# A change to a kernel

A Trainium2 kernel in raw Bass. Each change is traced through the code before it is run; then its result is given, and at the end why.

## The inputs

From the reference program:

~~~python
D_MODEL = 1024
BATCH = 1
SEQ = 512
DEPTH = 1
MIX_WIDTH = D_MODEL
MLSTM_WIDTH = MIX_WIDTH // 2
ATTN_WIDTH = MIX_WIDTH - MLSTM_WIDTH
MLSTM_HEADS = 4
MLSTM_HEAD_DIM = MLSTM_WIDTH // MLSTM_HEADS
MLSTM_QKV_BLOCK = 4
MLSTM_CONV = 5
MLSTM_CHUNK = 64
ATTN_HEAD_DIM = 64
ATTN_HEADS = ATTN_WIDTH // ATTN_HEAD_DIM
DILATED_PATTERNS = ((128, 1), (512, 4), (2048, 16))
ATTN_BLOCK = 64
REL_BUCKETS = 32
REL_MAX_DIST = 1024
N_EXPERTS = 16
EC_CAPACITY_FACTOR = 2
D_FF_EXPERT = 2 * D_MODEL
NORM_EPS = 1e-6
N_MOD = 6
PROJ_WIDTHS = (MLSTM_WIDTH, MLSTM_WIDTH, MLSTM_HEADS, MLSTM_HEADS, MLSTM_HEADS, MLSTM_HEADS,
               ATTN_WIDTH, ATTN_WIDTH, ATTN_WIDTH)
PROJ_TOTAL = sum(PROJ_WIDTHS)
DEPTH_2 = 2
N_META = 16
CHUNK = 128
PAD = (-N_META) % CHUNK
RET_HEADS = 4
RET_DK = 48
RET_DV = 96
RET_QK = RET_HEADS * RET_DK
RET_W = RET_HEADS * RET_DV
POOL_WINDOWS = (2, 4, 8, 16)
POOL_GROUP = 64
POOL_W = len(POOL_WINDOWS) * POOL_GROUP
FOX_HEADS = 6
FOX_DH = 64
def setup_inputs(seed=0):
    out = dict(first_inputs(seed))
    for name, value in second_inputs(seed + 1).items():
        if name != "x":
            out[name + "_2"] = value
    return out
def setup_inputs(seed=0):
    import zlib
    import numpy as np
    out = dict(_drawn_inputs(seed))
    spreads = {}
    factors = {'b_ada': 2.781,
     'norm1_g': 7.167,
     'conv_b': 5.921,
     'b_igate': 8.0,
     'mlstm_norm_g': 8.0,
     'mlstm_skip': 8.0,
     'q_norm_g': 8.0,
     'k_norm_g': 8.0,
     'rel_bias': 4.047,
     'norm2_g': 7.776,
     'b_router': 8.0,
     'ln_emb_g_2': 5.21,
     'ln_emb_b_2': 5.007,
     'ret_gn_g_2': 8.0,
     'ln1_g_2': 3.84,
     'ln1_b_2': 3.758,
     'ln2_g_2': 4.111,
     'ln2_b_2': 3.891}
    for name, (base, spread) in spreads.items():
        noise = np.random.default_rng([zlib.crc32(name.encode()), seed]).standard_normal(out[name].shape)
        drawn = base * np.exp(spread * noise) if base else spread * noise
        out[name] = jnp.asarray(drawn.astype(out[name].dtype))
    for name, factor in factors.items():
        out[name] = (out[name] * factor).astype(out[name].dtype)
    return out
~~~

## The kernel

This version passes the check below. Parts that the changes do not touch are left out, as marked.

~~~python
import math
from contextlib import ExitStack
import numpy as np
import concourse.bass as bass
from concourse import mybir
F32 = mybir.dt.float32
FR = mybir.dt.float32r
ALU = mybir.AluOpType
ACT = mybir.ActivationFunctionType
AX_X = mybir.AxisListType.X
P = 128
S = 512
D = 1024
KC = D // P
TT = S // P
SLOT = 4096
NSLOT = 6
MH, MD = 4, 128
AH, AD = 8, 64
TAPS = 5
NE, CAP, DFE = 16, 64, 2048
EPS1 = 1e-6
ROW_ADA, ROW_N1, ROW_C, ROW_N2, ROW_CW, ROW_CB, ROW_MG, ROW_SK, ROW_QG, ROW_KG = 0, 48, 56, 64, 72, 92, 96, 100, 104, 105
FIRST = 64
ROWS_A = 106
GROUP = 37
ROWS_B = 16 + 2 * GROUP
DIFFS = 2 * S - 1
ARENA = 24800
META = 16
L2 = S + META
LAYERS = 2
RH, RK, RV = 4, 48, 96
FH, FD = 6, 64
# ... lines 35 to 56 left out
    def count(self, stage, i=None):
        return self.start + (self.first[stage] + (self.size[stage] if i is None else i + 1))
# ... lines 59 to 63 left out
    def take(self, eng, banks, filled, stage, i):
        n = self.first[stage] + i
        eng.wait_ge(filled, self.start + (n + 1))
        return banks[(n + (self.start if self.base else 0)) % len(banks)]
def program(nc, a, out):
    with ExitStack() as ctx:
        def sb(name, shape):
            return ctx.enter_context(nc.sbuf_tensor(name, shape, F32))
        def sem(name):
            return ctx.enter_context(nc.semaphore(name))
        vpsum = ctx.enter_context(nc.psum_tensor("vpsum", [P, 4, 512], F32))
        apsum = ctx.enter_context(nc.psum_tensor("apsum", [P, 4, 512], F32))
        vbank = [vpsum[:, i, :] for i in range(4)]
        abank = [apsum[:, i, :] for i in range(4)]
        with ExitStack() as names:
            ring = names.enter_context(nc.sbuf_tensor("ring", [P, NSLOT, SLOT], F32))
            arena = names.enter_context(nc.sbuf_tensor("arena", [P, ARENA], F32))
        with ExitStack() as names:
            ring_r = names.enter_context(nc.sbuf_tensor("ring_r", [P, NSLOT, SLOT], F32))
            first_r = names.enter_context(nc.sbuf_tensor("first_r", [P, KC * S], F32))
# ... lines 84 to 92 left out
        def region(start, n, pattern, **kw):
            return arena[:, start:start + n].rearrange(pattern, **kw)
        R0 = 0
        xtok = region(R0, TT * D, "p (t d) -> p t d", t=TT)
        hT = region(R0, KC * S, "p (c t) -> p c t", c=KC)
        yT = region(R0, KC * S, "p (c t) -> p c t", c=KC)
        R1 = R0 + 4096
        xm = region(R1, MH * (S + 4), "p (c t) -> p c t", c=MH)
        htok = region(R1, TT * S, "p (t c) -> p t c", t=TT)
        R2 = R1 + MH * (S + 4)
        sigo = region(R2, MH * S, "p (c t) -> p c t", c=MH)
        R3 = R2 + MH * S
        xT = region(R3, KC * S, "p (c t) -> p c t", c=KC)
        sq = region(R3 + 4096, KC * S, "p (c t) -> p c t", c=KC)
# ... lines 107 to 132 stand in the diff
            return W[:, d, start:start + width]
        shared = sb("shared", [P, 2176])
        def share(start, n, pattern=None, rows=P, **kw):
            part = shared[0:rows, start:start + n]
            return part.rearrange(pattern, **kw) if pattern else part
        head_ones, flip = share(0, P), share(128, P)
        rowsA, rowsB = share(256, P, rows=ROWS_A), share(384, P, rows=ROWS_B)
# ... lines 140 to 151 left out
        ident = sb("ident", [P, P])
        ones = sb("ones", [P, P])
        colsA = sb("colsA", [P, ROWS_A])
# ... lines 155 to 161 left out
        wraw = sb("wraw", [P, 3, MH, 4])
        bmask = sb("bmask", [P, 32])
        qg8 = sb("qg8", [P, 1])
        ast = sb("ast", [P, 4, 4])
        hst = sb("hst", [P, 3, 16])
        den = sb("den", [P, 2, 2])
        bvec_d = nc.dram_tensor("bvec_d", (AH, DIFFS), F32, kind="Internal").ap()
        x_d = nc.dram_tensor("x_d", (P, KC * S), F32, kind="Internal").ap()
        btab = arena[0:33, R3 + 6144 + 1024:R3 + 6144 + 1024 + DIFFS]
        bvec = arena[0:AH, R3 + 6144 + 0:R3 + 6144 + DIFFS]
        bval = sb("bval", [33, AH])
        def mod_stages(lo, hi):
            return [st for i in range(lo, hi) for st in [(f"modrow{i}", 1), (f"modcol{i}", 1)]]
        def first_mods():
            return [(name, 1) for name in ("modrow0", "modrow1", "modcol0", "modrow2", "modcol1", "modrow3", "modcol2", "modcol3")]
# ... lines 177 to 199 stand in the diff
        loaded = [sem(f"loaded{i}") for i in range(NSLOT)]
        mod_used = sem("mod_used")
        vecA_in, vecB_in, x_in, gate_in, wraw_in, bias_in = sem("vecA_in"), sem("vecB_in"), sem("x_in"), sem("gate_in"), sem("wraw_in"), sem("bias_in")
        pool_const, dve_const = sem("pool_const"), sem("dve_const")
        dve_step, act_step = sem("dve_step"), sem("act_step")
# ... lines 205 to 213 stand in the diff
        h_high, h_low1, in_high, in_low = sem("h_high"), sem("h_low1"), sem("in_high"), sem("in_low")
        h_used, qk_scaled, h_normed, wgate_in, wgate_done, h2_scaled = sem("h_used"), sem("qk_scaled"), sem("h_normed"), sem("wgate_in"), sem("wgate_done"), sem("h2_scaled")
        wgate_rows = arena[:, 24336:24336 + KC * 16].rearrange("p (c n) -> p c n", c=KC)
        y_high, y_low, out_high, out_low = sem("y_high"), sem("y_low"), sem("out_high"), sem("out_low")
# ... lines 218 to 222 left out
        def row_used(i):
            return v_filled, V.count(f"modrow{i}")
        q_used, k_used, v_used = (v_filled, V.count("aqT")), (v_filled, V.count("akT")), (a_filled, A.count(f"av{TT - 1}"))
        xm_used, o_used = (v_filled, V.count("xm")), (a_filled, A.count("sigo"))
# ... lines 227 to 229 left out
        SLOT_OF = {name: place % NSLOT for name, place, _ in LOADS}
# ... lines 231 to 243 left out
        f_hi, f_lo = chunks(ring_r[:, 3, :]), chunks(first_r[:, :])
        y_hi = chunks(ring_r[:, 0, :])
# ... lines 246 to 301 left out
        EXPERT = D * DFE
# ... lines 303 to 369 left out
        FOX = [(pr, i) for pr in range(FP) for i in (TT, 0, 1, 2, 3)]
# ... lines 371 to 410 left out
        def unit_part(l, n, high, of=wring_r):
            words = unit_rows(n) * sum(cols for _, _, cols, _ in UNITS[n])
            return of[:, unit_slot(l, n), HALF2 * high:HALF2 * high + words]
        def unit_view(l, n, high, of=wring_r):
# ... lines 415 to 441 left out
        def _(sp):
# ... lines 443 to 467 left out
            def layer_unit(l, n):
                slot, at = unit_slot(l, n), 0
# ... lines 470 to 478 left out
                rows = unit_rows(n)
# ... lines 480 to 494 left out
        def _(pool):
# ... lines 496 to 503 left out
            pool.affine_select(out=bmask[:], in_=bmask[:], compare_op=ALU.is_ge, fill=0.0,
                               base=0, pattern=[[-4, 32]], channel_multiplier=1).then_inc(pool_const, 1)
            pool.wait_ge(pool_const, 6)
            pool.affine_select(out=bmask[:], in_=bmask[:], compare_op=ALU.is_ge, fill=0.0,
                               base=3, pattern=[[4, 32]], channel_multiplier=-1).then_inc(pool_const, 1)
            for i, nm in enumerate(("w_q_blk", "w_k_blk", "w_v_blk")):
                pool.dma_start(wraw[:, i, :, :], a[nm][0].rearrange("(h g) i j -> (g i) h j", h=MH)).then_inc(wraw_in, 16)
# ... lines 511 to 514 left out
                    for d in range(2):
                        pool.tensor_copy(wgate[:, :, k, 32 * q + 4 * d:32 * q + 4 * d + 4], wgate_rows[:, :, 8 * d + 4 * k:8 * d + 4 * k + 4]).then_inc(wgate_done, 1)
            def input_low(i):
# ... lines 518 to 537 stand in the diff
                if h % 4 < 2:
                    pool.wait_ge(loaded[at], 16 * NTH[f"out{i}"])
                    pool.wait_ge(*OUT_HIGH_FREE[i])
                    pool.tensor_copy(high.bitcast(FR), src).then_inc(out_high, 1)
# ... lines 542 to 548 stand in the diff
                    if jt < TT - 1:
                        pool.wait_ge(factor_done, 2 * ((TT - 1) * (u // TT) + jt) + d + 1)
                    else:
                        pool.wait_ge(a_freed, A.count(f"rows{u // TT}", d))
                    diagonal = E[:, u % 2, d, jt * P:jt * P + P]
# ... lines 554 to 581 left out
            def link(ins):
                steps[0] += 1
                ins.then_inc(pool_step, 1)
                pool.wait_ge(pool_step, steps[0])
            for l in range(LAYERS):
                for g in range(4):
                    r = 64 * (g % 2)
                    offset = l * (4 * 64 * 64) + g * 64 * 64
# ... lines 590 to 605 left out
                low, high, full = slice(0, 64), slice(64, 128), slice(0, 128)
# ... lines 607 to 624 left out
        def _(act):
# ... lines 626 to 635 left out
            def take(stage, i=0):
                return A.take(act, abank, a_filled, stage, i)
# ... lines 638 to 645 left out
            def input_high(i):
                at = SLOT_OF[f"in{i}"]
# ... lines 648 to 694 left out
            for t in range(TT):
                act.activation(av[:, t, :], take(f"av{t}")[:, :], ACT.Copy).then_inc(a_freed, 1)
# ... lines 697 to 702 left out
            for c in range(MH):
                act.activation(sigo[:, c, :], take("sigo", c)[:, :], ACT.Sigmoid).then_inc(a_freed, 1)
            act.wait_ge(m_done, 2)
# ... lines 706 to 728 stand in the diff
                               scale=1.0 if c < MH else 1.0 / math.sqrt(MD)).then_inc(a_freed, 1)
            act.wait_ge(gneg_done, 1)
            steps = 2
            for h in range(MH):
                for jt in range(TT):
                    u = h * TT + jt
                    for d in range(2):
                        b = take(f"rows{h}", d)
                        if u >= 2 and d == 0:
                            act.wait_ge(weight_done, u - 1)
                        elif u >= 2:
                            act.wait_ge(v_freed, V.count(f"score{(u - 2) // TT}", (u - 2) % TT))
                        lo, hi = (jt * P, S) if d == 0 else (0, jt * P + P)
                        r = 36 * d + h
                        diag = slice(jt * P, jt * P + P)
                        act.activation(E[:, u % 2, d, diag], b[:, diag], ACT.Relu, scale=-1.0,
                                       bias=gneg[:, jt, r:r + 1]).then_inc(act_step, 1)
# ... lines 746 to 753 left out
            for h in range(MH):
                for t in range(TT):
# ... lines 756 to 759 left out
                    act.activation(rms1[:, n % 4 * P:n % 4 * P + P], htok[:, t, h * P:h * P + P], ACT.Square,
                                   accum_out=hst[:, 0, 4 * h + t:4 * h + t + 1]).then_inc(hsq_done, 1)
# ... lines 762 to 777 left out
            def token_rows(i):
                b = take("h2tok", i)
                rows = h2tok[:, i // 2, :].rearrange("p (c q) -> p q c", c=KC)[:, 64 * (i % 2):64 * (i % 2) + 64, :]
# ... lines 781 to 844 left out
            for l in range(LAYERS):
                VLl, ALl = VL.layer(l), AL.layer(l)
                def take(stage, i=0):
                    return ALl.take(act, apair, a_filled, stage, i)
# ... lines 849 to 918 left out
                def heads_out(pr):
                    act.wait_ge(fo_filled, FP * l + pr + 1)
                    act.activation(mix_hi[:, 5 + pr, 0:S].bitcast(FR), abank[3][:, :], ACT.Copy).then_inc(m_high, 1)
                    act.wait_ge(turnM_filled, (FU + 1) * (FP * l + pr + 1))
                    act.activation(mix_hi[:, 5 + pr, S:L2].bitcast(FR), abank[2][:, 2 * P:2 * P + META], ACT.Copy).then_inc(m_high, 1)
                for u, (pr, i) in enumerate(FOX):
# ... lines 925 to 929 left out
                    for e in range(2):
                        act.wait_ge(v_freed, VLl.count(f"fs{u}", e))
                        x = flog[0:n, u % 2, e, 0:w]
                        act.activation(x, x, ACT.Exp, bias=ast[0:n, 2 * (u % 2) + e, 0:1], scale=-1.0,
                                       accum_out=ast[0:n, 2 * (u % 2) + e, 2:3]).then_inc(fprob_done, 1)
# ... lines 935 to 970 left out
        def _(dve):
            steps = [0]
            def link(ins):
                steps[0] += 1
                ins.then_inc(dve_step, 1)
                dve.wait_ge(dve_step, steps[0])
            def take(stage, i=0):
                return V.take(dve, vbank, v_filled, stage, i)
# ... lines 979 to 987 left out
            dve.memset(xm[:, :, 0:2], 0.0).then_inc(dve_const, 1)
            dve.memset(xm[:, :, S + 2:S + 4], 0.0).then_inc(dve_const, 1)
            for c in range(KC):
                dve.tensor_copy(xT[:, c, :], take("xT", c)[:, :]).then_inc(v_freed, 1)
            dve.tensor_copy(colsA[:, 0:FIRST], take("colsA")[:, 0:FIRST]).then_inc(v_freed, 1)
            dve.wait_ge(silu_c, 1)
            dve.tensor_copy(cs32[:], cs[:].rearrange("p (c o) -> p c o", o=1).broadcast_to([P, KC, 32])).then_inc(cs_ready, 1)
# ... lines 995 to 1001 stand in the diff
                dve.tensor_tensor(mod[:, f], take(f"modcol{i}")[:, 0:4], colsA[:, f], ALU.add).then_inc(v_freed, 1)
            def modulation(lo, hi):
                for i in range(lo, hi):
                    mod_row(i)
                    mod_col(i)
            dve.wait_ge(a_freed, A.count("ms1"))
            link(dve.reciprocal(rms1[:], rms1[:]))
# ... lines 1009 to 1022 left out
            def stream_low(c):
                dve.wait_ge(h_high, c + 1)
                dve.wait_ge(h_used, c + 1)
                dve.tensor_tensor(f_lo[:, c, :].bitcast(FR), hT[:, c, :], f_hi[:, c, :], ALU.subtract).then_inc(h_low1, 1)
            for c in range(KC):
                dve.tensor_scalar(hT[:, c, :], hT[:, c, :], g1s[:, c:c + 1], mod[:, c:c + 1], ALU.mult, ALU.add).then_inc(h_done, 1)
                if c >= 1:
                    stream_low(c - 1)
            dve.wait_ge(gate_in, 16 * 4)
            for k in range(2):
                dve.tensor_scalar(gates[0:40, k, :], take("gates", k)[0:40, :], bgate[:, k:k + 1], None, ALU.add).then_inc(v_freed, 1)
# ... lines 1034 to 1047 stand in the diff
            dve.memset(gates[0:40, 4, :], 0.0)
            dve.memset(negM[:], 0.0)
            link(dve.memset(gates[0:40, 2, :], 1.0))
            for q, way in ((0, 1), (32, -1)):
                rows = slice(q, q + 8)
                Bc = gates[rows, 4, ::way]
                link(dve.tensor_tensor_scan(Bc, gates[rows, 2, ::way], gates[rows, 1, ::way], 0.0, ALU.mult, ALU.add))
            for q, way in ((0, 1), (32, -1)):
                rows = slice(q, q + 8)
                link(dve.tensor_tensor(gates[rows, 3, :], gates[rows, 0, :], gates[rows, 4, :], ALU.subtract))
# ... lines 1058 to 1064 stand in the diff
                x_ = (aq if c < 4 else ak)[:, c % 4, :]
                g_ = qg8[:, 0:1] if c < 4 else colsA[:, ROW_KG:ROW_KG + 1]
                dve.scalar_tensor_tensor(x_, x_, g_, asq[:, c % 4, :], ALU.mult, ALU.mult).then_inc(qk_scaled, 1)
                if c >= 4:
# ... lines 1069 to 1133 stand in the diff
                for jt in range(TT):
                    u = h * TT + jt
                    b = take(f"score{h}", jt)
                    for d in range(2):
                        dve.wait_ge(factor_cut, 2 * u + d + 1)
                        lo, hi = (jt * P, S) if d == 0 else (0, jt * P + P)
                        dve.tensor_tensor(Wt(d, jt), b[:, lo:hi], E[:, u % 2, d, lo:hi], ALU.mult)\
                           .then_inc(weight_done if d == 0 else v_freed, 1)
                for t in range(TT):
# ... lines 1143 to 1150 left out
                    link(dve.reciprocal(den[:, 1, :], den[:, 0, :]))
                    dve.tensor_scalar(hn, vpsum[:, k, 0:MD], den[:, 1, 0:1], None, ALU.mult).then_inc(v_freed, 1)
                    dve.wait_ge(v_freed, V.count(f"hout{h}", 2 * t))
                    dve.scalar_tensor_tensor(hn, vpsum[:, k + 1, 0:MD], den[:, 1, 1:2], hn, ALU.mult, ALU.add).then_inc(v_freed, 1)
                    dve.wait_ge(v_freed, V.count(f"hout{h}", 2 * t + 1))
            dve.wait_ge(hrms_done, 1)
            link(dve.reciprocal(hst[:, 2, :], hst[:, 1, :]))
            for h in range(MH):
                for t in range(TT):
# ... lines 1160 to 1171 stand in the diff
                if h >= 1:
                    output_low(h - 1)
            output_low(MH - 1)
            dve.wait_ge(xre_in, 16)
            for c in range(KC):
                dve.scalar_tensor_tensor(x2[:, c, :], take("mix", c)[:, :], mod[:, 16 + c:17 + c], xre[:, c, :],
                                         ALU.mult, ALU.add).then_inc(v_freed, 1)
            link(dve.scalar_tensor_tensor(g2s[:], mod[:, 32:40], 1.0, colsA[:, ROW_N2:ROW_N2 + 8], ALU.add, ALU.mult))
            dve.wait_ge(a_freed, A.count("ms2"))
# ... lines 1181 to 1293 left out
                def take(stage, i=0):
                    return VLl.take(dve, vpair, v_filled, stage, i)
# ... lines 1296 to 1363 left out
                def heads_out(pr):
                    dve.wait_ge(m_high, MIXES * l + 5 + 2 * pr + 1)
                    dve.tensor_tensor(mix_lo[:, 5 + pr, 0:S].bitcast(FR), abank[3][:, :], mix_hi[:, 5 + pr, 0:S], ALU.subtract).then_inc(fo_freed, 1)
                    dve.wait_ge(m_high, MIXES * l + 5 + 2 * pr + 2)
                    dve.tensor_tensor(mix_lo[:, 5 + pr, S:L2].bitcast(FR), abank[2][:, 2 * P:2 * P + META], mix_hi[:, 5 + pr, S:L2], ALU.subtract).then_inc(turnM_freed, 1)
# ... lines 1369 to 1431 left out
        def _(pe):
            def vclaim(stage, i=0):
                return V.claim(pe, vbank, v_freed, stage, i)
            def aclaim(stage, i=0):
                return A.claim(pe, abank, a_freed, stage, i)
# ... lines 1437 to 1448 left out
            def mod_row(i):
                w = weights(f"ada{i}")
                b = vclaim(f"modrow{i}")
                for c in range(KC):
                    q = 32 * (c % 4)
                    last = pe.matmul(b[q:q + 32, :], cs32[:, c, :], w[:, c, :], start=c < 4, stop=c >= 4)
                last.then_inc(v_filled, 1)
            def mod_col(i):
                b = vclaim(f"modcol{i}")
                pe.wait_ge(v_freed, V.count(f"modrow{i}"))
                for j in range(4):
                    last = pe.matmul(b[:, j:j + 1], mod_buffer(i)[:, j * P:j * P + P], inv32[:], start=True, stop=True)
                last.then_inc(v_filled, 1)
# ... lines 1462 to 1520 left out
            for i in range(3):
                lo, hi = 400 * i, min(400 * i + 400, DIFFS)
# ... lines 1523 to 1536 left out
            for m in range(MH):
                mod_row(4 + m)
                dense(aclaim("sigo", m), w, stream, m, a_filled)
                mod_col(4 + m)
            pe.wait_ge(m_done, 2)
            pe.wait_ge(expm_done, 1)
            for i in range(2):
                b = vclaim("gcol", i)
# ... lines 1545 to 1598 stand in the diff
                    r = 36 * d + h
                    pe.matmul(b[:, :], ident[0:40, r:r + 1].broadcast_to([40, P]), negM[:], start=True, stop=True).then_inc(a_filled, 1)
                for jt in range(TT):
                    b = vclaim(f"score{h}", jt)
                    if jt == 0:
                        pe.wait_ge(a_freed, A.count("qkm"))
                    pe.matmul(b[:, :], km[:, h, jt * P:jt * P + P], qm[:, h, :], start=True, stop=True).then_inc(v_filled, 1)
                for t in range(TT):
                    for d in range(2):
# ... lines 1608 to 1613 left out
                        for jt in tiles:
                            at = (t - jt if d == 0 else t) * P
# ... lines 1616 to 1781 left out
                def vclaim(stage, i=0):
                    return VLl.claim(pe, vpair, v_freed, stage, i)
                def aclaim(stage, i=0):
                    return ALl.claim(pe, apair, a_freed, stage, i)
# ... lines 1786 to 2019 left out
    count = sum(((n % dil == 0) & (n // dil <= win // (2 * dil))).astype(np.int64) for win, dil in ((128, 1), (512, 4), (2048, 16)))
# ... lines 2021 to 2060 left out
~~~

## The check

Each version is built for the chip and then run in the instruction-level simulator with its race detector on. The run must end, and the outputs must be finite and agree with the reference within bounds. A version can fail by a data race, a semaphore race, a deadlock, NaN or inf, wrong values, a read of memory that it has not written, or a refusal by the build. The simulator fills memory that was never written with NaN and refuses most reads of bytes that still belong to an earlier tile.

## Change 1, to the kernel above

~~~diff
--- before.py
+++ after.py
@@ -107,26 +107,23 @@
         aq = region(R3, 4 * S, "p (c t) -> p c t", c=4)
         ak = region(R3 + 2048, 4 * S, "p (c t) -> p c t", c=4)
         av = region(R3 + 4096, 4 * S, "p (t c) -> p t c", t=TT)
-        atok = region(R3 + 6144, TT * S, "p (t c) -> p t c", t=TT)
         R4 = R3 + 8192
-        toep = region(R4, 2 * 896, "p (a x) -> p a x", a=2)
+        bias = region(R3 + 6144, 2 * 2 * 896, "p (a e x) -> p a e x", a=2, e=2)
+        weight = region(R3 + 9744, 2 * 2 * S, "p (a e x) -> p a e x", a=2, e=2)
+        weightT = region(R3 + 11792, 2 * 2 * S, "p (a e x) -> p a e x", a=2, e=2)
         asq = region(R4, 4 * S, "p (c t) -> p c t", c=4)
-        qz = region(R4 + 1792, 2 * S, "p (a x) -> p a x", a=2)
-        logit = region(R4 + 2816, 2 * S, "p (a x) -> p a x", a=2)
-        prob = region(R4 + 3840, 2 * S, "p (a x) -> p a x", a=2)
-        probT = region(R4 + 4864, 2 * S, "p (a x) -> p a x", a=2)
         gates = region(R4 + 2816, 5 * S, "p (k t) -> p k t", k=5)
         R5 = R4 + 5888
-        hankel = region(R5, 1024, "p (a x) -> p a x", a=1)
         modr = region(R5, 1024, "p (a x) -> p a x", a=2)
-        xc = region(R3, MH * S, "p (c t) -> p c t", c=MH)
+        xc = [region(at, S, "p t -> p t") for at in (R3 + 13840, R3 + 14352, R0 + 1024, R0 + 1536)]
+        tap = region(R0, S, "p t -> p t")
         qm = region(R3 + 2048, MH * S, "p (c t) -> p c t", c=MH)
         km = region(R3 + 4096, MH * S, "p (c t) -> p c t", c=MH)
         vm = region(R3 + 6144, TT * MH * 129, "p (t h d) -> p t h d", t=TT, h=MH)
-        wbd = region(R3 + 8208, 3 * MH * P, "p (i h d) -> p i h d", i=3, h=MH)
+        wbd = [region(at, MH * P, "p (h d) -> p h d", h=MH) for at in (R3 + 8208, R3 + 8720, R0 + 512)]
         W = region(R3 + 9744, 2 * 1280, "p (d x) -> p d x", d=2)
-        E = region(R3 + 12304, 2 * 2 * S, "p (a d t) -> p a d t", a=2, d=2)
-        assert R3 + 14352 <= R5 + 1024 <= ARENA
+        E = region(R3, 2 * 2 * S, "p (a d t) -> p a d t", a=2, d=2)
+        assert R3 + 14864 <= R5 + 1024 <= ARENA
         def Wt(d, jt):
             start, width = (sum(S - P * j for j in range(jt)), S - P * jt) if d == 0 else \
                            (sum(P * (j + 1) for j in range(jt)), P * (jt + 1))
@@ -177,23 +174,21 @@
         def attention_stages():
             for u in range(AU + 2):
                 if u < AU:
-                    if u % TT == 0:
-                        yield f"toep{u // TT}", 2
-                    yield f"logits{u}", 1
-                if u >= 2:
-                    yield f"aout{u - 2}", 1
+                    yield f"logits{u}", 2
                 if u in MOD_ROW_AT:
                     yield f"modrow{MOD_ROW_AT[u]}", 1
                 if u - 1 in MOD_ROW_AT:
                     yield f"modcol{MOD_ROW_AT[u - 1]}", 1
-        AU = AH * TT
-        MOD_ROW_AT = {1 + 4 * k: 8 + k for k in range(4)}
+        PAIRS = AH // 2
+        AU = PAIRS * TT
+        MOD_ROW_AT = {0: 11, 3: 8, 4: 9, 6: 10}
+        MOD_PREV = {11: 7, 8: 11, 9: 8, 10: 9}
         V = Plan([("xT", KC), ("colsA", 1)] + first_mods() + [("gates", 2), ("aqT", 4), ("akT", 4), ("colsA2", 1), ("colsB", 1), ("bvec", 3),
                   ("xm", MH)] + mod_stages(4, 8) + [("gcol", 2)] + list(attention_stages())
                  + [("vm", TT)] + [st for h in range(MH) for st in [(f"score{h}", TT), (f"hout{h}", 2 * TT)]]
                  + [("ymT", MH), ("mix", KC), ("route", TT), ("affE", 1), ("rankE", 1)])
         A = Plan([("ms1p", 1), ("ms1", 1)] + [st for t in range(TT) for st in [(f"av{t}", 1), (f"ss{t}", 1)]] + [(f"ss{c}", 1) for c in range(4, 8)]
-                 + [("sigo", MH), ("probT", AU), ("yaT", 4), ("qkm", 2 * MH)] + [(f"rows{h}", 2) for h in range(MH)]
+                 + [("sigo", MH), ("qkm", 2 * MH)] + [(f"rows{h}", 2) for h in range(MH)]
                  + [("ms2p", 1), ("ms2", 1), ("h2tok", 2 * TT)])
         v_filled, v_freed = sem("v_filled"), sem("v_freed")
         a_filled, a_freed = sem("a_filled"), sem("a_freed")
@@ -205,9 +200,12 @@
         silu_c, cs_ready, sq_done, h_done, x_stored = sem("silu_c"), sem("cs_ready"), sem("sq_done"), sem("h_done"), sem("x_stored")
         conv_done, xc_done, wbd_done = sem("conv_done"), sem("xc_done"), sem("wbd_done")
         logf_part, m_done, expm_done = sem("logf_part"), sem("m_done"), sem("expm_done")
-        asq_done, qk_normed, gneg_done = sem("asq_done"), sem("qk_normed"), sem("gneg_done")
-        bvec_out, hankel_in, hankel_used = sem("bvec_out"), sem("hankel_in"), sem("hankel_used")
-        qz_done, logits_done, prob_done = sem("qz_done"), sem("logits_done"), sem("prob_done")
+        asq_done, gneg_done = sem("asq_done"), sem("gneg_done")
+        bvec_out, bias_tiles = sem("bvec_out"), sem("bias_tiles")
+        exp_done, prob_done = sem("exp_done"), sem("prob_done")
+        turn_full, turn_read = (sem("turn_full0"), sem("turn_full1")), (sem("turn_read0"), sem("turn_read1"))
+        pair_out, ya_high, ya_low = sem("pair_out"), sem("ya_high"), sem("ya_low")
+        tap_step, late_conv, wbd_v = sem("tap_step"), sem("late_conv"), sem("wbd_v")
         factor_done, factor_cut, weight_done = sem("factor_done"), sem("factor_cut"), sem("weight_done")
         hsq_done, hrms_done, hnorm_done, ym_done = sem("hsq_done"), sem("hrms_done"), sem("hnorm_done"), sem("ym_done")
         out_sem = sem("out_sem")
@@ -518,20 +516,37 @@
                 pool.wait_ge(in_high, i + 1)
                 k = SLOT_OF[f"in{i}"]
                 pool.tensor_tensor(ring_r[:, k, :].bitcast(FR), ring[:, k, :], ring_r[:, HIGH_SLOT[i], :], ALU.subtract).then_inc(in_low, 1)
-            def load_hankel(h):
-                pool.dma_start(hankel[:, 0, 0:896], bass.AP(bvec_d.tensor, bvec_d.offset + h * DIFFS, [[1, P], [1, 896]])).then_inc(hankel_in, 16)
+            def load_bias(pr):
+                pool.dma_start(bias[:, pr % 2, :, :], bass.AP(bvec_d.tensor, bvec_d.offset + 2 * pr * DIFFS, [[1, P], [DIFFS, 2], [1, 896]])).then_inc(bias_tiles, 16)
             for i in (Q_W, K_W, V_W):
                 input_low(i)
             pool.wait_ge(v_freed, V.count("bvec"))
             pool.dma_start(bvec_d, bvec).then_inc(bvec_out, 16)
             pool.wait_ge(bvec_out, 16)
-            load_hankel(0)
+            load_bias(0)
             input_low(XM_W)
             input_low(O_W)
-            for h in range(AH):
-                if h >= 1:
-                    pool.wait_ge(v_filled, V.count(f"toep{h - 1}"))
-                    load_hankel(h)
+            pool.wait_ge(qk_scaled, 8)
+            load_bias(1)
+            pool.wait_ge(*o_used)
+            pool.wait_ge(v_freed, V.count("xm"))
+            taps = [0]
+            def linked(ins):
+                taps[0] += 1
+                ins.then_inc(tap_step, 1)
+                pool.wait_ge(tap_step, taps[0])
+            for c in (2, 3):
+                linked(pool.tensor_scalar(xc[c], xm[:, c, 0:S], colsA[:, ROW_CW + c:ROW_CW + c + 1],
+                                          colsA[:, ROW_CB + c:ROW_CB + c + 1], ALU.mult, ALU.add))
+                for w in range(1, TAPS):
+                    r = ROW_CW + 4 * w + c
+                    linked(pool.tensor_scalar(tap, xm[:, c, w:w + S], colsA[:, r:r + 1], None, ALU.mult))
+                    added = pool.tensor_tensor(xc[c], xc[c], tap, ALU.add)
+                    if w < TAPS - 1:
+                        linked(added)
+                added.then_inc(late_conv, 1)
+                pool.wait_ge(late_conv, c - 1)
+            def output_part(h):
                 i, k = h // 4, h % 2
                 at, words = SLOT_OF[f"out{i}"], slice(2048 * k, 2048 * k + 2048)
                 src, high, low = ring[:, at, words], ring_r[:, OUT_HIGH_SLOT[i], words], ring_r[:, at, words]
@@ -542,7 +557,15 @@
                 else:
                     pool.wait_ge(out_high, 2 * i + 2)
                     pool.tensor_tensor(low.bitcast(FR), src, high, ALU.subtract).then_inc(out_low, 1)
-                pool.wait_ge(hankel_in, 16 * (h + 1))
+            pool.wait_ge(v_freed, V.count(f"logits{TT - 1}"))
+            load_bias(2)
+            for h in range(4):
+                output_part(h)
+            pool.wait_ge(v_freed, V.count(f"logits{2 * TT - 1}"))
+            load_bias(3)
+            for h in range(4, 8):
+                output_part(h)
+            pool.wait_ge(bias_tiles, 16 * PAIRS)
             for u in range(MH * TT):
                 jt = u % TT
                 for d, way in ((0, 1), (1, -1)):
@@ -706,23 +729,23 @@
             act.activation(gates[0:40, 4, :], gates[0:40, 4, :], ACT.Exp, scale=-1.0).then_inc(expm_done, 1)
             for u in range(AU + 1):
                 if u < AU:
-                    act.wait_ge(logits_done, u + 1)
-                    if u >= 2:
-                        act.wait_ge(a_filled, A.count("probT", u - 2))
-                    act.activation(prob[:, u % 2, :], logit[:, u % 2, :], ACT.Exp, bias=ast[:, u % 4, 1:2],
-                                   accum_out=ast[:, u % 4, 2:3]).then_inc(prob_done, 1)
+                    for e in range(2):
+                        act.wait_ge(v_freed, V.count(f"logits{u}", e))
+                        x, at = weight[:, u % 2, e, :], 2 * (u % 2) + e
+                        act.activation(x, x, ACT.Exp, bias=ast[:, at, 0:1], scale=-1.0, accum_out=ast[:, at, 2:3]).then_inc(exp_done, 1)
                 if u >= 1:
                     v = u - 1
-                    b = take("probT", v)
                     if v >= 2:
-                        act.wait_ge(v_filled, V.count(f"aout{v - 2}"))
-                    act.activation(probT[:, v % 2, :], b[:, :], ACT.Copy).then_inc(a_freed, 1)
-            for c in range(4):
-                b = take("yaT", c)
-                act.activation(y_hi[:, 4 + c, :].bitcast(FR), b[:, :], ACT.Copy).then_inc(y_high, 1)
+                        act.wait_ge(pair_out, v - 1)
+                    for e in range(2):
+                        act.wait_ge(turn_full[e], v + 1)
+                        act.activation(weightT[:, v % 2, e, :], abank[e][:, :], ACT.Copy).then_inc(turn_read[e], 1)
             for c in range(MH):
-                act.wait_ge(conv_done, c + 1)
-                act.activation(xc[:, c, :], xc[:, c, :], ACT.Silu).then_inc(xc_done, 1)
+                if c < 2:
+                    act.wait_ge(conv_done, c + 1)
+                else:
+                    act.wait_ge(late_conv, c - 1)
+                act.activation(xc[c], xc[c], ACT.Silu).then_inc(xc_done, 1)
             for c in range(2 * MH):
                 b = take("qkm", c)
                 act.activation((qm if c < MH else km)[:, c % MH, :], b[:, :], ACT.Copy,
@@ -995,7 +1018,7 @@
             def mod_row(i):
                 b = take(f"modrow{i}")
                 if i >= 2:
-                    dve.wait_ge(v_filled, V.count(f"modcol{i - 2 if i < 4 else i - 1}"))
+                    dve.wait_ge(v_filled, V.count(f"modcol{i - 2 if i < 4 else MOD_PREV.get(i, i - 1)}"))
                 dve.tensor_copy(mod_buffer(i), b[:, :]).then_inc(v_freed, 1)
             def mod_col(i):
                 f = slice(4 * i, 4 * i + 4)
@@ -1034,14 +1057,14 @@
             stream_low(KC - 1)
             dve.wait_ge(x_stored, 16)
             for c in range(4):
-                dve.tensor_copy(aq[:, c, :], take("aqT", c)[:, :]).then_inc(v_freed, 1)
+                dve.tensor_copy(aq[:, c, ::-1], take("aqT", c)[:, :]).then_inc(v_freed, 1)
             for c in range(4):
                 dve.tensor_copy(ak[:, c, :], take("akT", c)[:, :]).then_inc(v_freed, 1)
             dve.tensor_copy(colsA[:, FIRST:ROWS_A], take("colsA2")[:, FIRST:ROWS_A]).then_inc(v_freed, 1)
             dve.tensor_copy(colsB[:], take("colsB")[:, 0:ROWS_B]).then_inc(v_freed, 1)
             for i in range(3):
                 lo, hi = 400 * i, min(400 * i + 400, DIFFS)
-                dve.tensor_copy(bvec[:, lo:hi], take("bvec", i)[0:AH, 0:hi - lo]).then_inc(v_freed, 1)
+                dve.tensor_scalar(bvec[:, lo:hi], take("bvec", i)[0:AH, 0:hi - lo], -1.0, None, ALU.mult).then_inc(v_freed, 1)
             dve.wait_ge(logf_part, 1)
             link(dve.scalar_tensor_tensor(gates[0:40, 1, :], gates[0:40, 1, :], 0.0, gates[0:40, 2, :], ALU.min, ALU.subtract))
             dve.memset(gates[0:40, 3, :], 0.0)
@@ -1058,7 +1081,7 @@
                 link(dve.tensor_tensor_scan(negM[rows, ::way], gates[rows, 3, ::way], gates[rows, 3, ::way], 0.0, ALU.max, ALU.max))
                 link(dve.tensor_tensor(gates[rows, 4, :], gates[rows, 4, :], negM[rows, :], ALU.add))
                 dve.tensor_scalar(negM[rows, :], negM[rows, :], -1.0, None, ALU.mult).then_inc(m_done, 1)
-            link(dve.tensor_scalar(qg8[:], colsA[:, ROW_QG:ROW_QG + 1], 1.0 / math.sqrt(AD), None, ALU.mult))
+            link(dve.tensor_scalar(qg8[:], colsA[:, ROW_QG:ROW_QG + 1], -1.0 / math.sqrt(AD), None, ALU.mult))
             for c in range(8):
                 dve.wait_ge(a_freed, A.count(f"ss{c}"))
                 link(dve.reciprocal(asq[:, c % 4, :], asq[:, c % 4, :]))
@@ -1069,65 +1092,75 @@
                     dve.tensor_copy(xm[:, c - 4, 2:S + 2], take("xm", c - 4)[:, :]).then_inc(v_freed, 1)
                 if c == 7:
                     dve.wait_ge(qk_scaled, 8)
-            modulation(4, 8)
+            def early_conv(c):
+                link(dve.tensor_scalar(xc[c], xm[:, c, 0:S], colsA[:, ROW_CW + c:ROW_CW + c + 1],
+                                       colsA[:, ROW_CB + c:ROW_CB + c + 1], ALU.mult, ALU.add))
+                for w in range(1, TAPS):
+                    r = ROW_CW + 4 * w + c
+                    added = dve.scalar_tensor_tensor(xc[c], xm[:, c, w:w + S], colsA[:, r:r + 1], xc[c], ALU.mult, ALU.add)
+                    if w < TAPS - 1:
+                        link(added)
+                added.then_inc(conv_done, 1)
+            dve.wait_ge(v_freed, V.count("xm"))
+            for i in range(4, 8):
+                mod_row(i)
+                if i < 6:
+                    early_conv(i - 4)
+                mod_col(i)
             for i in range(2):
                 dve.tensor_copy(gcol[:, TT * i:TT * i + TT, :], take("gcol", i)[:, 0:160].rearrange("p (k r) -> p k r", r=40)).then_inc(v_freed, 1)
             dve.wait_ge(v_freed, V.count("gcol"))
             dve.tensor_scalar(gneg[:], gcol[:, 0:TT, :], -1.0, None, ALU.mult).then_inc(gneg_done, 1)
-            dve.memset(qz, 0.0).then_inc(qk_normed, 1)
-            dve.wait_ge(qk_normed, 1)
-            dve.wait_ge(bvec_out, 16)
-            for u in range(AU + 2):
+            dve.wait_ge(wraw_in, 48)
+            dve.wait_ge(pool_const, 7)
+            def block_diagonal(i, done):
+                for h in range(MH):
+                    dve.tensor_tensor(wbd[i][:, h, :].rearrange("p (g j) -> p g j", j=4),
+                                      wraw[:, i, h:h + 1, :].broadcast_to([P, 32, 4]),
+                                      bmask[:].rearrange("p (g o) -> p g o", o=1).broadcast_to([P, 32, 4]),
+                                      ALU.mult).then_inc(done, 1)
+            def normalised(u):
+                dve.wait_ge(exp_done, 2 * u + 2)
+                at = 2 * (u % 2)
+                link(dve.reciprocal(ast[:, at:at + 2, 3], ast[:, at:at + 2, 2]))
+                for e in range(2):
+                    x = weight[:, u % 2, e, :]
+                    dve.tensor_scalar(x, x, ast[:, at + e, 3:4], None, ALU.mult).then_inc(prob_done, 1)
+            def heads_out(pr):
+                dve.wait_ge(pair_out, TT * (pr + 1))
+                if pr == 0:
+                    dve.wait_ge(*row_used(10))
+                high = y_hi[:, 4 + pr, ::-1]
+                dve.tensor_copy(high.bitcast(FR), abank[2 + pr % 2][:, :]).then_inc(ya_high, 1)
+                dve.wait_ge(ya_high, pr + 1)
+                dve.tensor_tensor(f_lo[:, 4 + pr, ::-1].bitcast(FR), abank[2 + pr % 2][:, :], high, ALU.subtract).then_inc(ya_low, 1)
+            for u in range(AU + 1):
                 if u < AU:
-                    h, qt = divmod(u, TT)
+                    pr, qt = divmod(u, TT)
                     if qt == 0:
-                        if h >= 2:
-                            dve.wait_ge(v_filled, V.count(f"logits{u - TT - 1}"))
-                        rows = slice(AD * (h % 2), AD * (h % 2) + AD)
-                        dve.tensor_copy(qz[rows, h % 2, :], aq[rows, h // 2, :]).then_inc(qz_done, 1)
-                        for i in range(2):
-                            dve.tensor_copy(toep[:, h % 2, 448 * i:448 * i + 448], take(f"toep{h}", i)[:, 0:448]).then_inc(v_freed, 1)
-                        dve.wait_ge(v_freed, V.count(f"toep{h}"))
-                    b = take(f"logits{u}")
-                    if u >= 2:
-                        dve.wait_ge(prob_done, u - 1)
-                    off = 384 - P * qt
-                    dve.tensor_tensor_reduce(out=logit[:, u % 2, :], in0=b[:, :], in1=toep[:, h % 2, off:off + S], scale=1.0,
-                                             scalar=-3e38, op0=ALU.add, op1=ALU.max,
-                                             accum_out=ast[:, u % 4, 0:1]).then_inc(v_freed, 1)
-                    dve.wait_ge(v_freed, V.count(f"logits{u}"))
-                    dve.tensor_scalar(ast[:, u % 4, 1:2], ast[:, u % 4, 0:1], -1.0, None, ALU.mult).then_inc(logits_done, 1)
-                if u >= 2:
-                    v = u - 2
-                    h, qt = divmod(v, TT)
-                    link(dve.reciprocal(ast[:, v % 4, 3:4], ast[:, v % 4, 2:3]))
-                    b = take(f"aout{v}")
-                    dve.tensor_scalar(atok[:, qt, AD * h:AD * h + AD], b[:, 0:AD], ast[:, v % 4, 3:4], None, ALU.mult).then_inc(v_freed, 1)
+                        dve.wait_ge(bias_tiles, 16 * (pr + 1))
+                    for e in range(2):
+                        if u >= 2:
+                            dve.wait_ge(turn_full[e], u - 1)
+                        dve.tensor_tensor_reduce(out=weight[:, u % 2, e, :], in0=take(f"logits{u}", e)[:, :], in1=bias[:, pr % 2, e, P * qt:P * qt + S],
+                                                 scale=1.0, scalar=3e38, op0=ALU.add, op1=ALU.min,
+                                                 accum_out=ast[:, 2 * (u % 2) + e, 0:1]).then_inc(v_freed, 1)
+                if u >= 1:
+                    normalised(u - 1)
                 if u in MOD_ROW_AT:
                     mod_row(MOD_ROW_AT[u])
                 if u - 1 in MOD_ROW_AT:
                     mod_col(MOD_ROW_AT[u - 1])
-            for c in range(4):
-                dve.wait_ge(y_high, c + 1)
-                dve.tensor_tensor(f_lo[:, 4 + c, :].bitcast(FR), A.take(dve, abank, a_filled, "yaT", c)[:, :], y_hi[:, 4 + c, :], ALU.subtract).then_inc(a_freed, 1)
-            for c in range(MH):
-                link(dve.tensor_scalar(xc[:, c, :], xm[:, c, 0:S], colsA[:, ROW_CW + c:ROW_CW + c + 1],
-                                       colsA[:, ROW_CB + c:ROW_CB + c + 1], ALU.mult, ALU.add))
-                for w in range(1, TAPS):
-                    r = ROW_CW + 4 * w + c
-                    tap = dve.scalar_tensor_tensor(xc[:, c, :], xm[:, c, w:w + S], colsA[:, r:r + 1], xc[:, c, :], ALU.mult, ALU.add)
-                    if w < TAPS - 1:
-                        link(tap)
-                tap.then_inc(conv_done, 1)
-            dve.wait_ge(wraw_in, 48)
-            dve.wait_ge(pool_const, 7)
-            for i in range(3):
-                for h in range(MH):
-                    dve.tensor_tensor(wbd[:, i, h, :].rearrange("p (g j) -> p g j", j=4),
-                                      wraw[:, i, h:h + 1, :].broadcast_to([P, 32, 4]),
-                                      bmask[:].rearrange("p (g o) -> p g o", o=1).broadcast_to([P, 32, 4]),
-                                      ALU.mult).then_inc(wbd_done, 1)
+                if u % TT == 3 and u >= 7:
+                    heads_out(u // TT - 1)
+                if u == 9:
+                    dve.wait_ge(*o_used)
+                    block_diagonal(2, wbd_v)
+            dve.wait_ge(v_freed, V.count(f"logits{AU - 1}"))
+            for i in range(2):
+                block_diagonal(i, wbd_done)
             dve.memset(vm[:, :, :, MD:MD + 1], 1.0).then_inc(wbd_done, 1)
+            heads_out(PAIRS - 1)
             for t in range(TT):
                 dve.tensor_copy(vm[:, t, :, 0:MD], take("vm", t)[:, :].rearrange("p (h d) -> p h d", h=MH)).then_inc(v_freed, 1)
             for h in range(MH):
@@ -1160,12 +1193,12 @@
                     hn = htok[:, t, h * P:h * P + P]
                     dve.tensor_scalar(hn, hn, hst[:, 2, 4 * h + t:4 * h + t + 1], None, ALU.mult).then_inc(hnorm_done, 1)
             def output_low(h):
-                dve.wait_ge(y_high, 4 + h + 1)
+                dve.wait_ge(y_high, h + 1)
                 dve.tensor_tensor(f_lo[:, h, :].bitcast(FR), yT[:, h, :], y_hi[:, h, :], ALU.subtract).then_inc(y_low, 1)
             for h in range(MH):
-                link(dve.tensor_scalar(xc[:, h, :], xc[:, h, :], colsA[:, ROW_SK + h:ROW_SK + h + 1], None, ALU.mult))
+                link(dve.tensor_scalar(xc[h], xc[h], colsA[:, ROW_SK + h:ROW_SK + h + 1], None, ALU.mult))
                 b = take("ymT", h)
-                dve.scalar_tensor_tensor(yT[:, h, :], b[:, :], colsA[:, ROW_MG + h:ROW_MG + h + 1], xc[:, h, :],
+                dve.scalar_tensor_tensor(yT[:, h, :], b[:, :], colsA[:, ROW_MG + h:ROW_MG + h + 1], xc[h],
                                          ALU.mult, ALU.add).then_inc(v_freed, 1)
                 dve.wait_ge(v_freed, V.count("ymT", h))
                 dve.tensor_tensor(yT[:, h, :], yT[:, h, :], sigo[:, h, :], ALU.mult).then_inc(ym_done, 1)
@@ -1545,54 +1578,56 @@
                 for k in range(TT):
                     last = pe.transpose(b[:, 40 * k:40 * k + 40], gates[0:40, 3 + i, k * P:k * P + P], ident[0:40, 0:40])
                 last.then_inc(v_filled, 1)
-            pe.wait_ge(qk_normed, 1)
+            pe.wait_ge(qk_scaled, 8)
+            pe.wait_ge(a_freed, A.count("sigo"))
+            def attention_logits(u):
+                pr, qt = divmod(u, TT)
+                for e in range(2):
+                    rows = slice(AD * e, AD * e + AD)
+                    pe.matmul(vclaim(f"logits{u}", e)[:, :], aq[rows, pr, P * qt:P * qt + P], ak[rows, pr, :], start=True, stop=True).then_inc(v_filled, 1)
+            def attention_turns(u):
+                for e in range(2):
+                    pe.wait_ge(prob_done, 2 * u + e + 1)
+                    if u >= 1:
+                        pe.wait_ge(turn_read[e], u)
+                    for kt in range(TT):
+                        last = pe.transpose(abank[e][:, kt * P:kt * P + P], weight[:, u % 2, e, kt * P:kt * P + P], ident[:])
+                    last.then_inc(turn_full[e], 1)
+            def attention_values(u):
+                pr, qt = divmod(u, TT)
+                if qt == 0 and pr >= 2:
+                    pe.wait_ge(ya_low, pr - 1)
+                for kt in range(TT):
+                    for e in range(2):
+                        pe.wait_ge(turn_read[e], u + 1)
+                        hv = slice(AD * (2 * pr + e), AD * (2 * pr + e) + AD)
+                        last = pe.matmul(abank[2 + pr % 2][AD * e:AD * e + AD, P * qt:P * qt + P], av[:, kt, hv], weightT[:, u % 2, e, kt * P:kt * P + P],
+                                         start=kt == 0, stop=kt == TT - 1)
+                last.then_inc(pair_out, 1)
             for u in range(AU + 2):
                 if u < AU:
-                    h, qt = divmod(u, TT)
-                    if qt == 0:
-                        pe.wait_ge(hankel_in, 16 * (h + 1))
-                        for i in range(2):
-                            pe.matmul(vclaim(f"toep{h}", i)[:, 0:448], flip[:], hankel[:, 0, 448 * i:448 * i + 448],
-                                      start=True, stop=True).then_inc(v_filled, 1)
-                        pe.wait_ge(qz_done, h + 1)
-                    b = vclaim(f"logits{u}")
-                    pe.matmul(b[:, :], qz[:, h % 2, qt * P:qt * P + P], ak[:, h // 2, :], start=True, stop=True).then_inc(v_filled, 1)
+                    attention_logits(u)
                 if 1 <= u <= AU:
-                    v = u - 1
-                    b = aclaim("probT", v)
-                    pe.wait_ge(prob_done, v + 1)
-                    for kt in range(TT):
-                        last = pe.transpose(b[:, kt * P:kt * P + P], prob[:, v % 2, kt * P:kt * P + P], ident[:])
-                    last.then_inc(a_filled, 1)
+                    attention_turns(u - 1)
                 if u >= 2:
-                    v = u - 2
-                    h = v // TT
-                    b = vclaim(f"aout{v}")
-                    pe.wait_ge(a_freed, A.count("probT", v))
-                    for kt in range(TT):
-                        last = pe.matmul(b[:, 0:AD], probT[:, v % 2, kt * P:kt * P + P], av[:, kt, AD * h:AD * h + AD],
-                                         start=kt == 0, stop=kt == TT - 1)
-                    last.then_inc(v_filled, 1)
+                    attention_values(u - 2)
                 if u in MOD_ROW_AT:
                     mod_row(MOD_ROW_AT[u])
                 if u - 1 in MOD_ROW_AT:
                     mod_col(MOD_ROW_AT[u - 1])
-            pe.wait_ge(v_freed, V.count(f"aout{AU - 1}"))
-            for c in range(4):
-                b = aclaim("yaT", c)
-                for t in range(TT):
-                    last = pe.transpose(b[:, t * P:t * P + P], atok[:, t, c * P:c * P + P], ident[:])
-                last.then_inc(a_filled, 1)
-            pe.wait_ge(wbd_done, 3 * MH + 1)
-            pe.wait_ge(a_freed, A.count("yaT"))
-            for m in range(2 * MH):
-                pe.wait_ge(xc_done, m % MH + 1)
-                pe.matmul(aclaim("qkm", m)[:, :], wbd[:, m // MH, m % MH, :], xc[:, m % MH, :], start=True, stop=True).then_inc(a_filled, 1)
+            pe.wait_ge(wbd_v, MH)
             for t in range(TT):
                 b = vclaim("vm", t)
                 for h in range(MH):
-                    last = pe.matmul(b[:, h * P:h * P + P], xm[:, h, 2 + t * P:2 + t * P + P], wbd[:, 2, h, :], start=True, stop=True)
+                    last = pe.matmul(b[:, h * P:h * P + P], xm[:, h, 2 + t * P:2 + t * P + P], wbd[2][:, h, :], start=True, stop=True)
                 last.then_inc(v_filled, 1)
+            pe.wait_ge(wbd_done, 2 * MH + 1)
+            pe.wait_ge(ya_low, PAIRS)
+            for e in range(2):
+                pe.wait_ge(turn_read[e], AU)
+            for m in range(2 * MH):
+                pe.wait_ge(xc_done, m % MH + 1)
+                pe.matmul(aclaim("qkm", m)[:, :], wbd[m // MH][:, m % MH, :], xc[m % MH], start=True, stop=True).then_inc(a_filled, 1)
             for h in range(MH):
                 for d in range(2):
                     b = aclaim(f"rows{h}", d)
~~~

### Trace

1. The hunks, in the diff's order.
 - Arena: `atok`, `toep`, `qz`, `logit`, `prob`, `probT` and `hankel` go. `bias`, `weight` and `weightT` come. `xc`, `wbd` and `E` move, and `tap` is new.
 - Plans: two `logits` banks per u, 16 units, `MOD_ROW_AT = {0: 11, 3: 8, 4: 9, 6: 10}`. `probT` and `yaT` leave plan A.
 - Semaphores: `bias_tiles`, `exp_done`, `prob_done`, `turn_full/read`, `pair_out`, `ya_high/low`, `tap_step`, `late_conv`, `wbd_v`.
 - Pool: `load_bias` replaces `load_hankel`; Pool convolves channels 2 and 3; `output_part` is regrouped.
 - ACT: the exponential works in place, `weightT` is copied from `abank[e]`, and the `yaT` copies go.
 - DVE: `aq` is reversed, `bvec` and `qg8` are negated, `early_conv`, `normalised` and `heads_out` are added, and `y_high` is renumbered.
 - PE: 64-row logits, transposes into `abank[0..1]`, values into `abank[2..3]`, and `vm` before `qkm`.

2. Arena offsets, relative to R3 = 8208. R4 is +8192 and R5 is +14080. `bias[0]` is 6144..7936, `bias[1]` 7936..9728, `weight` 9744..11792, `weightT` 11792..13840, `xc[0]` 13840..14352 and `xc[1]` 14352..14864. R5+1024 is +15104, or 23312 absolute, below 24800, so the assertion holds.

3. Do `xc[0]` and `xc[1]` destroy modulation rows, since `modr` is 14080..15104? `early_conv(0)` runs between `mod_row(4)` and `mod_col(4)`. `mod_buffer` is left out, but the old `hankel` filled the first 896 words of that range while rows 4..11 were in use in the passing version. A 512-word buffer for those rows therefore cannot be in `modr`. Rows 0..3 are finished by then in DVE order. No conflict follows.

4. Older contents under the new views. `bias[0]` covers `bvec` (6144..7167), and `pool.wait_ge(bvec_out, 16)` precedes its load. `btab` ends at 8191, and its PE reads precede `v_freed` of `bvec`. `bias[1]` covers part of `asq`, and `pool.wait_ge(qk_scaled, 8)` precedes that load. `weightT` covers `gates[3..4]`, whose PE reads for `gcol` precede the first `turn_full`.

5. Do `tap`, `wbd[2]`, `xc[2]` and `xc[3]`, at R0+0..2048, overwrite a live `hT`? Pool waits `o_used` and `v_freed` for `xm`, and DVE waits `o_used` at u = 9. `stream_low` is earlier on DVE and itself waits `h_high`. Later `yT[2]` and `yT[3]` coincide exactly with `xc[2]` and `xc[3]`, so the final operation is in place at equal addresses. These are ordered.

6. Signs and reversal. Row p of unit qt holds token q = 511 - 128qt - p. The bias read is `bvec[128qt + p + k]`, which equals `bvec[511 - q + k]`, the old Toeplitz index. The largest load index is 127 + 895 = 1022, inside 1023. Both terms are negated, min replaces max, and `scale=-1.0` with the min as bias gives exp(logit - max). `y_hi[:, 4 + pr, ::-1]` restores token order. Output row 64e + d is the right channel of chunk 4 + pr. The values agree.

7. PE, ACT and DVE trips.
 - u = 0: two logits are reduced into `weight[0]`, then row 11 is copied.
 - u = 1: DVE reduces logits 1, then `normalised(0)` waits `exp_done` 2, which ACT supplies. PE's `attention_turns(0)` waits `prob_done` 1 and 2.
 - u = 7: `weight[1]` waits `turn_full[e]` >= 6, the transpose of unit 5. `heads_out(0)` waits `pair_out` 4, from PE loop 5, and `modrow10`, from loop 6.
 - PE loop 10 begins pr = 2 and needs `ya_low` >= 1, given by that `heads_out(0)`.
 - u = 15: `heads_out(2)` needs `pair_out` 12, from PE loop 13.
 - The last `heads_out(3)` needs 16, from loop 17. No cycle appears here.

8. Modulation at u = 4: PE fills `modrow9` then `modcol8`, as the plan lists. DVE's `mod_row(9)` waits for filled `modcol8`; its bank needs the fourth item back, `modrow8`, already freed. The load order of `ada11` is in omitted `LOADS`, so nothing is concluded from it.

9. PSUM. Matmuls for e = 0 and e = 1 write partitions 0..63 and 64..127 of one bank. The Trainium skill's page "PSUM — Partial Sum Buffer" makes the start flag clear bits per bank and quadrant, so the two interleaved groups do not disturb each other. A new qt clears bits but not earlier columns' data. Logits for the two row groups use consecutive banks. Transposes wait `turn_read[e]`, and reuse of banks 2 and 3 waits `ya_low`. `qkm` reuses all four only after `ya_low` 4 and `turn_read` 16.

10. Tail reuse. `vm` and `wbd[0..1]` over `bias` follow DVE's last logits reduction, and `bias_tiles` 64 has been awaited. `W` over `weight` and `weightT` follows `pair_out` 16. `E` over `aq`, `qm` over `ak` and `km` over `av` are written after PE fills that follow the last reads. `y_high` now comes only from the four mLSTM chunks, matching `h + 1`; any PE wait on it is left out.

11. Pool convolution. Each dependent step is linked through `tap_step`. Channel 2 ends with `late_conv` 1, awaited by `c - 1 = 1`, and channel 3 with 2. All operands are in SBUF, and `xm` and `colsA` are covered by `v_freed` of `xm`.

12. `bias_tiles`, one semaphore for four DMAs. Pool issues `load_bias(0)`, two `input_low` calls, `pool.wait_ge(qk_scaled, 8)`, and then `load_bias(1)`. Each load ends in `.then_inc(bias_tiles, 16)`. DVE runs `dve.wait_ge(bias_tiles, 16 * (pr + 1))`, so 16 at pr = 0. What orders load 0's completion before load 1's issue? `qk_scaled` comes from DVE instructions before the first wait on `bias_tiles`. Pool's only wait on it is `pool.wait_ge(bias_tiles, 16 * PAIRS)`, after all four. Nothing printed orders the two.

13. Could the shared queue order them? The Trainium skill's page "DMA: Bandwidth & Descriptors" says that each of 16 engines posts its own increment, that two DMAs in flight on one semaphore can satisfy the first wait with the second's increments, and that sharing a queue does not order them. For instance 10 from load 0 and 6 from load 1 meet 16 while `bias[0]` is incomplete. The removed loop held `pool.wait_ge(hankel_in, 16 * (h + 1))` after each load, so only one was in flight.

14. Later loads. `load_bias(2)` follows `logits3`, which needed only 16, so load 1 may be open and the wait for 32 is ambiguous. `load_bias(3)` follows `logits7`, which needed 32, so loads 2 and 3 may overlap at the wait for 48. Load 0 has a long head start, so measured values may well be right; a detector that judges by ordering still objects.

15. Weighing. Layout, banks, signs and handshakes close on printed lines, with load order and some consumers unseen. The one fault found is the threshold of 16 on `bias_tiles`, which increments of loads 0 and 1 can jointly meet. Its data consequence, an unordered read of `bias[0]`, is secondary. The forecast is a semaphore race first met at pr = 0. The remaining doubt is whether the detector treats the Pool queue's increments as ordered.

Verdict before the run: it fails with a semaphore race (chance of passing: 36 in 100).

### Result

The version failed with a semaphore race.

~~~text
SemaphoreRace: DVE (I-2857) waits for semaphore $135 bias_tiles >= 16, which can be met by Pool (I-535) (incremented it to 16) and also by Pool (I-541) (incremented it to 32): on hardware the wait may pass after either.
~~~

## Trying a fix

Steps 12 and 13 found it: Pool I-535 is `load_bias(0)`, I-541 is `load_bias(1)`, and semaphore $135's threshold 16 is DVE's at pr = 0. Step 14's later overlaps need the same cure: each load must issue only after every earlier load has completed.

~~~diff
--- before.py
+++ after.py
@@ -518,4 +518,6 @@
                 pool.tensor_tensor(ring_r[:, k, :].bitcast(FR), ring[:, k, :], ring_r[:, HIGH_SLOT[i], :], ALU.subtract).then_inc(in_low, 1)
             def load_bias(pr):
+                if pr >= 1:
+                    pool.wait_ge(bias_tiles, 16 * pr)
                 pool.dma_start(bias[:, pr % 2, :, :], bass.AP(bvec_d.tensor, bvec_d.offset + 2 * pr * DIFFS, [[1, P], [DIFFS, 2], [1, 896]])).then_inc(bias_tiles, 16)
             for i in (Q_W, K_W, V_W):
~~~

Loads 1, 2 and 3 now follow completed counts of 16, 32 and 48, so every increment beyond a DVE threshold is ordered after those it counted. Each new wait concerns a load already issued, so it adds no cycle, and the final 64 stays. The printed handshakes close elsewhere; the remaining risk is a second fault hidden behind the first, chiefly in the omitted `LOADS`, since row 11 now precedes row 8. Chance of passing: 80 in 100.

The patched version passed the check.

The run confirms that ordering the loads removes the race, and nothing else of the change is taken back; the patched version was not run on a chip. The patch cures the fault but adds more order than the data need. "must issue only after every earlier load has completed" holds only for one shared semaphore with DVE's thresholds of `16 * (pr + 1)`: one for each `bias` slot would also do. The overlap between bias loads is given up. The risk seen in `LOADS` did not show.

## Why change 1 failed

The deciding rule is in the Trainium skill's page "DMA: Bandwidth & Descriptors": only the full count of a DMA's increments shows that its data has landed, and a second DMA in flight on the same semaphore can fill that count. A chip could therefore read an incomplete `bias[0]`, though load 0's head start may hide it. Before the change, `pool.wait_ge(hankel_in, 16 * (h + 1))` after each load kept one in flight.

The trace in hindsight. Step 12 decided it, with step 13 supplying the rule. Step 14 located the same fault at 32 and 48, which the message does not name; the patched version orders all three.

Step 3 inferred the place of `mod_buffer`, which is left out, and step 4 likewise relied on omitted `btab` reads. Step 15's doubt about Pool queue order is settled: the checker does not treat the increments of these two loads as ordered. The patched version's pass also supports steps 5 to 11 in the simulator.

To carry over. When a change starts a DMA before the previous one on the same semaphore has been awaited, check whether some wait orders the first completion before the second issue; otherwise a wait for the first 16 can be met by both.
